# A change to a kernel

A Trainium2 kernel in raw Bass. Each change is traced through the code before it is run; then its result is given, and at the end why.

## The inputs

From the reference program:

~~~python
D_MODEL = 1024
BATCH = 1
SEQ = 1024
DEPTH = 1
DEC_BATCH = 8
DEC_SEQ = 16
PAST_LEN = 512
CHUNK = 64
RET_HEADS = 4
RET_DK = D_MODEL // RET_HEADS
RET_DV = D_MODEL // RET_HEADS
HG_DK = 128
HG_HEADS = D_MODEL // HG_DK
HG_DV = D_MODEL // HG_HEADS
HG_BLOCK = 16
D_FF = 4 * D_MODEL
ROPE_BASE = 10000.0
EPS = 1e-6
RET_QK = RET_HEADS * RET_DK
RET_V = RET_HEADS * RET_DV
HG_QK = HG_HEADS * HG_DK
HG_V = HG_HEADS * HG_DV
IN_SIZES = (RET_QK, RET_QK, RET_V, RET_V, HG_QK, HG_QK, HG_V, HG_V, D_MODEL, D_MODEL)
D_IN = RET_QK * 2 + RET_V * 2 + HG_QK * 2 + HG_V * 2 + D_MODEL * 2
kernel_name = 'retnet_hgrn2_gated_parallel_stream'
_drawn_inputs = setup_inputs
def setup_inputs(seed: int = 0) -> dict:
    key = jax.random.key(seed)
    ks = jax.random.split(key, 16)
    f32 = jnp.float32
    nrm = lambda k, shape, s: jax.random.normal(k, shape, f32) * s
    return {
        'x_prompt': nrm(ks[0], (BATCH, SEQ, D_MODEL), 1.0),
        'x_sample': nrm(ks[1], (DEC_BATCH, DEC_SEQ, D_MODEL), 1.0),
        'state_ret': nrm(ks[2], (DEPTH, DEC_BATCH, RET_HEADS, RET_DK, RET_DV), 0.5),
        'state_hgrn': nrm(ks[3], (DEPTH, DEC_BATCH, HG_HEADS, HG_DK, HG_DV), 0.5),
        'lb_logits': nrm(ks[4], (DEPTH + 1, HG_QK), 0.5),
        'w_in': nrm(ks[5], (DEPTH, D_MODEL, D_IN), D_MODEL ** -0.5),
        'w_a': nrm(ks[6], (DEPTH, RET_V, D_MODEL), RET_V ** -0.5),
        'w_b': nrm(ks[7], (DEPTH, HG_V, D_MODEL), HG_V ** -0.5),
        'w_out': nrm(ks[8], (DEPTH, D_MODEL, D_MODEL), D_MODEL ** -0.5),
        'w_up': nrm(ks[9], (DEPTH, D_MODEL, D_FF), D_MODEL ** -0.5),
        'w_down': nrm(ks[10], (DEPTH, D_FF, D_MODEL), D_FF ** -0.5),
        'g_pre_mix': 1.0 + nrm(ks[11], (DEPTH, D_MODEL), 0.05),
        'g_post_mix': 1.0 + nrm(ks[12], (DEPTH, D_MODEL), 0.05),
        'g_pre_ffn': 1.0 + nrm(ks[13], (DEPTH, D_MODEL), 0.05),
        'g_post_ffn': 1.0 + nrm(ks[14], (DEPTH, D_MODEL), 0.05),
    }
def setup_inputs(seed=0):
    import zlib
    import numpy as np
    out = dict(_drawn_inputs(seed))
    spreads = {}
    factors = {}
    for name, (base, spread) in spreads.items():
        noise = np.random.default_rng([zlib.crc32(name.encode()), seed]).standard_normal(out[name].shape)
        drawn = base * np.exp(spread * noise) if base else spread * noise
        out[name] = __import__('jax').numpy.asarray(drawn.astype(out[name].dtype))
    for name, factor in factors.items():
        out[name] = (out[name] * factor).astype(out[name].dtype)
    return out
~~~

## The kernel

This version passes the check below. Parts that the changes do not touch are left out, as marked.

~~~python
import concourse.bass as bass
from concourse import mybir
from contextlib import ExitStack
F32 = mybir.dt.float32
F32R = mybir.dt.float32r
U32 = mybir.dt.uint32
ALU = mybir.AluOpType
ACT = mybir.ActivationFunctionType
P = 128
D = 1024
KT = D // P
TP = 1024
NS, TS = 8, 16
T = TP + NS * TS
NT = T // P
NTP = TP // P
CH = T // 3
NC = 3
TPC = NT // NC
RH, RD = 4, 256
HH, HD = 8, 128
# ... lines 22 to 44 left out
def program(nc, a, o, scr):
    ctx = ExitStack()
    with ctx:
        def sem(name):
            return ctx.enter_context(nc.semaphore(name))
        def sb(name, shape, dt=F32, stack=ctx):
            return stack.enter_context(nc.sbuf_tensor(name, shape, dt))
# ... lines 52 to 57 left out
        WRAW = [sb(f"WRAW{i}", [P, 1024]) for i in range(2)]
        WHI = [sb(f"WHI{i}", [P, KT, P], F32R) for i in range(2)]
        WLO = [sb(f"WLO{i}", [P, KT, P], F32R) for i in range(2)]
        ident = sb("ident", [P, P])
        gcol = sb("gcol", [P, 2, KT])
        mhalf = sb("mhalf", [P, 1])
        LB = sb("LB", [P, 2, HH])
        LBM = sb("LBM", [P, HH])
        LBC = sb("LBC", [P, 2, HH])
        ssc = sb("ssc", [P, 2 * NT])
        msc = sb("msc", [P, 2 * NT])
        rsc = sb("rsc", [P, 2 * NT])
        dss, dms, drs = sb("dss", [P, 2 * NT]), sb("dms", [P, NT]), sb("drs", [P, NT])
# ... lines 71 to 76 stand in the diff
        TM = [sb(f"TM{i}", [P, 4, P], F32, p0) for i in range(2)]
        SQJ = sb("SQJ", [P, D], F32, p0)
        p0.close()
        pa = ExitStack()
        ZST = [sb(f"ZST{i}", [P, T], F32, pa) for i in range(2)]
        KVT = [sb(f"KVT{i}", [P, 2, 256], F32, pa) for i in range(2)]
        ATT = [sb(f"ATT{i}", [P, P], F32, pa) for i in range(2)]
        SQ = sb("SQ", [P, 2, CH], F32, pa)
        SG = sb("SG", [P, 2, CH], F32, pa)
        MS = sb("MS", [P, TPC], F32, pa)
        RST = sb("RST", [P, TPC], F32, pa)
        DG = sb("DG", [P, TPC, P], F32, pa)
        UB = sb("UB", [P, 2, CH], F32, pa)
# ... lines 90 to 96 stand in the diff
        KR = sb("KR", [P, 2, T], F32, pr)
        CS = sb("CS", [P, 2, T], F32, pr)
        RTMP = sb("RTMP", [P, 2, CH], F32, pr)
        PTMP = sb("PTMP", [P, 2, CH], F32, pr)
        ZQ = sb("ZQ", [P, 2, T], F32, pr)
        ZK = sb("ZK", [P, 2, T], F32, pr)
        ZG = [sb(f"ZG{i}", [P, 2, CH], F32, pr) for i in range(2)]
        QX = ZQ
        HC = sb("HC", [P, 4 * P + 12], F32, pr)
        XI = HC[:, 0:2 * P].rearrange("p (a n) -> p a n", a=2)
        DM = HC[:, 2 * P:4 * P].rearrange("p (a n) -> p a n", a=2)
        ZETA, G128, G16 = (HC[:, 4 * P + i:4 * P + i + 1] for i in range(3))
        SR = sb("SR", [P, 2, RD], F32, pr)
        S8B = sb("S8B", [P, 4, 2, RD], F32, pr)
        S8A = ZK[:, :, :].rearrange("p a t -> p (a t)")[:, 0:4 * 2 * RD].rearrange("p (b d e) -> p b d e", b=4, d=2)
        KZ8 = [sb(f"KZ8{i}", [P, RD], F32, pr) for i in range(2)]
        pr.close()
        ph = ExitStack()
        HZ = [sb(f"HZ{i}", [P, T], F32, ph) for i in range(4)]
        FG = HZ[1]
        KE = [sb(f"KE{i}", [P, LEV - 1, CH], F32, ph) for i in range(2)]
        UAX = [sb(f"UAX{i}", [P, CH], F32, ph) for i in range(2)]
        FT = sb("FT", [P, CH], F32, ph)
        KK, PP, RR = (sb(n, [P, T], F32, ph) for n in ("KK", "PP", "RR"))
        QP, KRH = (sb(n, [P, T], F32, ph) for n in ("QP", "KRH"))
        OH = QP
# ... lines 123 to 129 stand in the diff
        ph.close()
        pa.close()
        pb = ExitStack()
        MIX = sb("MIX", [P, KT, T], F32, pb)
        pb1 = ExitStack()
        UR1 = sb("UR1", [P, KT, T], F32, pb1)
        pb1.close()
        sb("hold_wo", [P, 2 * KT * D], F32, pb)
        MG = [sb(f"MG{i}", [P, T], F32, pb) for i in range(2)]
        pb.close()
        pd = ExitStack()
        sb("hold_mix", [P, KT, T], F32, pd)
        WOH, WOL = sb("WOH", [P, KT, D], F32R, pd), sb("WOL", [P, KT, D], F32R, pd)
# ... lines 143 to 170 left out
        class Heads:
            def __init__(self, k):
# ... lines 173 to 177 left out
                self.t_full, self.kv = sem(f"{k}_t_full"), sem(f"{k}_kv")
                self.sc, self.att = sem(f"{k}_sc"), sem(f"{k}_att")
                self.o_full, self.o_ev = sem(f"{k}_o_full"), sem(f"{k}_o_ev")
                self.st_full, self.st_ev = sem(f"{k}_st_full"), sem(f"{k}_st_ev")
                self.kz8 = sem(f"{k}_kz8")
                self.sq, self.rb, self.ms = sem(f"{k}_sq"), sem(f"{k}_rb"), sem(f"{k}_ms")
                self.sg, self.w_ok, self.u_ok = sem(f"{k}_sg"), sem(f"{k}_w_ok"), sem(f"{k}_u_ok")
# ... lines 185 to 187 left out
        R, H = Heads("r"), Heads("h")
# ... lines 189 to 210 left out
        def z_block(n):
            if n < 32:
                h, j = divmod(n, 8)
                return (j // 2) * D + h * RD + (j % 2) * P, n
            if n < 40:
                h, j = divmod(n - 32, 4)
                return (4 + j) * D + h * HD, n
            i, j = divmod(n - 40, HG_BLOCKS)
            if i < 6 and j < 4:
                return (4 + j) * D + (i + 2) * HD, 40 + 4 * i + j
# ... lines 221 to 248 left out
        def ret_mixed(e):
            e.wait_ge(R.att, 9 * RH + 1)
        def ret_done(e):
            e.wait_ge(R.u_st, 16 * 3 * RH + 16)
            e.wait_ge(R.sr_st, 16 * RH + 16)
            for s in R.s8_st:
                e.wait_ge(s, 32 * RH + 16)
        def hg_done(e):
            e.wait_ge(H.u_st, 16 * 3 * HH + 16)
            e.wait_ge(H.sr_st, 16 * HH + 16)
            e.wait_ge(H.s8_st[0], 16 * HH + 16)
# ... lines 260 to 263 left out
        def _(sp):
# ... lines 265 to 277 left out
            def rows(tt, dst, s):
# ... lines 279 to 281 left out
            def store_u(h, c):
                sp.wait_ge(H.u_ok, 3 * h + c + 2)
                sp.dma_start(us[KT + h, :, c * CH:(c + 1) * CH], UB[:, 0, :]).then_inc(H.u_st, 16)
            for tt in range(2):
                rows(tt, XR[tt], x_in[tt])
# ... lines 287 to 289 left out
            for tt in range(2, NT):
                rows(tt, XR[tt], x_in[tt])
# ... lines 292 to 298 left out
            sp.dma_start(RM[:, :], a["c_rows"]).then_inc(c_in2, 16)
# ... lines 300 to 305 left out
            for h in range(RH):
                for j in range(8):
# ... lines 308 to 310 left out
                    if j == 0:
                        z_stored(n - 1)
                        if h:
                            sp.wait_ge(R.o_ev, 9 * h + 1)
                            sp.wait_ge(R.u_ok, 3 * h + 1)
                            sp.wait_ge(R.st_ev, 16 * h + 1)
# ... lines 317 to 336 left out
                    for c in range(NC):
                        if j == (4, 5, 7)[c]:
# ... lines 339 to 342 left out
                            sp.dma_start(us[2 * h:2 * h + 2, :, c * CH:(c + 1) * CH].rearrange("e p t -> p e t"),
                                         UB[:, :, :]).then_inc(R.u_st, 16)
                sp.wait_ge(R.st_ev, 16 * h + 9)
                sp.dma_start(o["ret_p"][0, 0, h].rearrange("(d p) e -> p d e", p=P), SR[:, :, :]).then_inc(R.sr_st, 16)
                sp.wait_ge(R.st_ev, 16 * h + 17)
                for g, t8 in enumerate((S8A, S8B[:, :, :, :])):
# ... lines 349 to 354 left out
            def load_ua():
# ... lines 356 to 360 left out
                for c in (1, 2):
                    cs = slice(c * CH, (c + 1) * CH)
# ... lines 363 to 368 left out
            for h in range(HH):
                for j in range(HG_BLOCKS):
# ... lines 371 to 381 left out
                    if j == HG_BLOCKS - 1:
                        sp.wait_ge(H.att, 9 * h + 10)
                        if h < HH - 1:
# ... lines 385 to 391 left out
                sp.wait_ge(H.st_ev, 16 * h + 9)
                sp.dma_start(o["hg_p"][0, 0, h], SH[:, :]).then_inc(H.sr_st, 16)
                sp.wait_ge(H.st_ev, 16 * h + 17)
# ... lines 395 to 414 left out
            for t in range(NT):
                if t >= 2:
                    sp.wait_ge(d_x1, t - 1)
                rows(t, XI2[t % 2], xi_in[t % 2])
# ... lines 419 to 455 left out
            sp.wait_ge(H.sr_st, 16 * HH + 16)
            sp.wait_ge(H.s8_st[0], 16 * HH + 16)
        @block.tensor
        def _(pe):
# ... lines 460 to 469 left out
            def gemm(n, m, p, c, first=False, w=None, part=range(KT), beside=None):
# ... lines 471 to 474 left out
                s = slice(c * CH, (c + 1) * CH)
# ... lines 476 to 483 left out
            for s in (R.rb, H.rb, R.st_full, H.st_full):
# ... lines 485 to 494 left out
            pe.wait_ge(n_xh, 2 * NT)
            pe.wait_ge(n_xl, 2 * NT)
            gemm(0, 0, 0, NC - 1, first=True)
            for c in range(NC):
                gemm(1, 0, 1, c)
            with pe.Fori(1, 4) as m:
                for p in range(2):
                    for c in range(NC):
                        gemm(2 * m + p, m, p, c)
            def ret_a(h, t):
                s = slice(t * P, (t + 1) * P)
                if t == 0:
# ... lines 507 to 513 stand in the diff
                for e in range(2):
                    last = pe.transpose(PT[:, (2 + e) * P:(3 + e) * P], KR[:, e, s], ident[:, :])
                last.then_inc(R.t_full, 1)
                pe.wait_ge(R.att, 9 * h + t + 1)
                pe.matmul(PSC[:, 0:P], KR[:, 0, s], QR[:, 0, s], start=True, stop=False)
                pe.matmul(PSC[:, 0:P], KR[:, 1, s], QR[:, 1, s], start=False, stop=True).then_inc(R.sc, 1)
            def ret_b(h, t):
                s = slice(t * P, (t + 1) * P)
                kv, at = KVT[t % 2], ATT[t % 2]
                pe.wait_ge(R.kv, 9 * h + t + 2)
                pe.wait_ge(R.att, 9 * h + t + 2)
                pe.wait_ge(R.o_ev, 9 * h + t + 1)
                pe.wait_ge(R.st_ev, 16 * h + t + 1)
                for e in range(2):
                    es = slice(e * P, (e + 1) * P)
                    last = pe.matmul(PO[:, es], kv[:, 0, es], at[:, :], start=(e == 0), stop=(t == 0), skip_group_check=True)
                    if 0 < t < NT - 1:
                        for d in range(2):
                            last = pe.matmul(PO[:, es], SR[:, d, es], QX[:, d, s], start=False, stop=(d == 1), skip_group_check=True)
                last.then_inc(R.o_full, 1)
                for d in range(2):
                    last = pe.matmul(PST[:, d * RD:(d + 1) * RD], kv[:, 1, d * P:(d + 1) * P], kv[:, 0, :],
                                     start=(d == 0), stop=(d == 1), skip_group_check=True)
                last.then_inc(R.st_full, 1)
            def stream_out(h, b, e):
                st = S8A[:, b, :, :] if b < 4 else S8B[:, b - 4, :, :]
                if b == 0 and e == 0:
                    pe.wait_ge(R.o_ev, 9 * h + NT)
                    pe.wait_ge(R.s8_in[0], 32 * h + 32)
                    pe.wait_ge(R.s8_in[1], 32 * h + 32)
                for d in range(2):
                    pe.matmul(PO[:, e * P + b * TS:e * P + (b + 1) * TS], st[:, d, e * P:(e + 1) * P],
                              QX[:, d, TP + b * TS:TP + (b + 1) * TS], start=(b + d + e == 0), stop=False,
                              skip_group_check=True)
            def ret_b8(h):
# ... lines 549 to 566 stand in the diff
                    last = pe.matmul(PO[:, es], kv[:, 0, es], at[:, :], start=False, stop=True, skip_group_check=True)
                last.then_inc(R.o_full, 1)
            def head_sum(K, h, c, ne):
                pe.wait_ge(K.sq, 3 * h + c + 1)
                pe.wait_ge(K.w_ok, 3 * h + c + 1)
                if c == 2:
                    pe.wait_ge(K.st_ev, 16 * h + 17)
                for r in range(TPC):
                    for e in range(ne):
                        last = pe.matmul(PRB[:, r:r + 1], SQ[:, e, r * P:(r + 1) * P], ones[:, 0:1],
                                         start=(e == 0), stop=(e == ne - 1))
                last.then_inc(K.rb, 1)
            def head_spread(K, h, c):
                pe.wait_ge(K.dg, 3 * h + c + 1)
                pe.matmul(PRB[:, 0:CH], ones[:, :], DG[:, :, :].rearrange("p r t -> p (r t)"),
                          start=True, stop=True).then_inc(K.rbb, 1)
            with pe.Fori(0, RH) as h:
                for s in range(RET_SLOTS):
                    j, c = divmod(s, NC)
                    gemm(8 + 8 * h + j, 4 + 4 * h + j // 2, j % 2, c,
                         beside=(lambda b: stream_out(h, b, 0)) if s == RA + NT else None)
                    for i in range(NC):
                        if s == R_NORM[i]:
                            head_sum(R, h, i, 2)
                        if s == R_NORM[i] + 1:
                            head_spread(R, h, i)
                    for t in range(NT):
                        if s == RA + t:
                            ret_a(h, t)
                        if s == RA + 1 + t:
                            ret_b(h, t) if t < NT - 1 else ret_b8(h)
            def hg_a(h, t):
                s = slice(t * P, (t + 1) * P)
                c, r = divmod(t, TPC)
# ... lines 601 to 607 stand in the diff
                pe.wait_ge(H.kv, 9 * h + t + 1)
                pe.wait_ge(H.att, 9 * h + t + 1)
                pe.transpose(PT[:, 0:P], HZ[2][:, s], ident[:, :])
                pe.transpose(PT[:, P:2 * P], KRH[:, s], ident[:, :]).then_inc(H.t_full, 1)
                pe.matmul(PSC[:, 0:64], KK[:, s], HZ[0][:, t * P:(t + 1) * P:2], start=True, stop=True,
                          skip_group_check=True)
                kt = slice(r * P, (r + 1) * P)
                qt = slice(r * 64, (r + 1) * 64)
                last = pe.matmul(PSC[:, 64:192].rearrange("p (l n) -> p l n", l=2), KE[c % 2][:, 0, kt],
                                 QE[c % 2][:, 0:2, qt], start=True, stop=True, skip_group_check=True)
                for l in range(2, LEV if t < NT - 1 else LEVS):
                    last = pe.matmul(PSC[:, 64 + 64 * l:128 + 64 * l], KE[c % 2][:, l - 1, kt], QE[c % 2][:, l, qt],
                                     start=True, stop=True, skip_group_check=True)
                last.then_inc(H.sc, 1)
            def hg_b(h, t):
                s = slice(t * P, (t + 1) * P)
                kv, at = KVT[t % 2], ATT[t % 2]
                pe.wait_ge(H.kv, 9 * h + t + 2)
                pe.wait_ge(H.att, 9 * h + t + 2)
                pe.wait_ge(H.o_ev, 9 * h + t + 1)
                pe.wait_ge(H.st_ev, 16 * h + t + 1)
                if t == NT - 1:
                    pe.wait_ge(H.s8_in[0], 16 * h + 16)
                last = pe.matmul(PO[:, 0:P], kv[:, 0, 0:P], at[:, :], start=True, stop=(t == 0), skip_group_check=True)
                if 0 < t < NT - 1:
                    last = pe.matmul(PO[:, 0:P], SH[:, :], QP[:, s], start=False, stop=True, skip_group_check=True)
                if t == NT - 1:
                    for b in range(NS):
                        last = pe.matmul(PO[:, b * TS:(b + 1) * TS], SH8[:, b, :], QP[:, TP + b * TS:TP + (b + 1) * TS],
                                         start=False, stop=(b == NS - 1), skip_group_check=True)
                last.then_inc(H.o_full, 1)
# ... lines 639 to 654 stand in the diff
            pe.wait_ge(R.w_ok, 3 * RH + 1)
            def hg_pair(i):
                for u in range(2):
                    h = 2 * i + u
                    for s in range(HG_SLOTS):
                        j, c = divmod(s, NC)
                        jj = HG_BLOCKS * u + j
                        gemm(40 + 10 * i + jj, 20 + 5 * i + jj // 2, jj % 2, c)
                        for x in range(NC):
                            if s == H_NORM[x]:
                                head_sum(H, h, x, 1)
                            if s == H_NORM[x] + 1:
                                head_spread(H, h, x)
# ... lines 668 to 671 left out
            with pe.Fori(0, HH // 2) as i:
# ... lines 673 to 684 left out
                            for c in range(NC):
                                gemm(NRB + 2 * i + p, None, p, c)
                else:
                    for n in range(NRB + KT + 2, NB1):
                        for c in range(NC):
                            gemm(n, None, n % 2, c, w=w_item(n))
            def up(g, b, c):
                s = slice(c * CH, (c + 1) * CH)
                for k in range(KT):
                    pe.matmul(psum[c][:, 0:CH], WHI[b % 2][:, k, :], XH[:, k, s], start=(k == 0), stop=False)
                    pe.matmul(psum[c][:, 0:CH], WHI[b % 2][:, k, :], XL[:, k, s], start=False, stop=False)
                    last = pe.matmul(psum[c][:, 0:CH], WLO[b % 2][:, k, :], XH[:, k, s], start=False, stop=(k == KT - 1))
# ... lines 697 to 703 stand in the diff
            pe.wait_ge(H.w_ok, 3 * HH + 1)
            for t in range(NT + 2):
                if t < NT:
                    s = slice(t * P, (t + 1) * P)
                    pe.wait_ge(sp_hi, 6 * KT + KT * (t // TPC + 1))
                    pe.wait_ge(sp_lo, 6 * KT + KT * (t // TPC + 1))
                    if t == 1:
                        pe.wait_ge(ev, NC * NB1 - 1)
                    if t == 2:
                        pe.wait_ge(ev, NC * NB1)
                    if t >= 2:
                        pe.wait_ge(d_x1, t - 1)
                    for q in range(2):
                        bank = row_bank(t, q)
                        ns = slice(512 * q, 512 * (q + 1))
                        for k in range(KT):
                            pe.matmul(bank[:, :], XH[:, k, s], WOH[:, k, ns], start=(k == 0), stop=False)
                            pe.matmul(bank[:, :], XH[:, k, s], WOL[:, k, ns], start=False, stop=False)
                            last = pe.matmul(bank[:, :], XL[:, k, s], WOH[:, k, ns], start=False, stop=(k == KT - 1))
# ... lines 723 to 735 left out
            def mlp(g, first):
# ... lines 737 to 744 left out
                for t in range(NT):
                    s = slice(t * P, (t + 1) * P)
                    pe.wait_ge(f_ul, 12 * g + 10 + t // TPC)
                    for q in range(2):
                        x = 2 * t + q
                        bank = psum[3 + x % 5]
                        ns = slice(512 * q, 512 * (q + 1))
# ... lines 752 to 755 left out
                        for k in range(4):
                            pe.matmul(bank[:, :], UH[:, k, s], WDH[:, k, ns], start=(k == 0), stop=False)
                            pe.matmul(bank[:, :], UH[:, k, s], WDL[:, k, ns], start=False, stop=False)
                            last = pe.matmul(bank[:, :], UL[:, k, s], WDH[:, k, ns], start=False, stop=(k == 3))
# ... lines 760 to 764 left out
        def _(act):
            ch = Chain(act, act_ch)
            def copy(dst, src):
                return act.activation(dst, src, ACT.Copy)
# ... lines 769 to 792 left out
            for tt in range(NT + 1):
                if tt < NT - 1:
                    first_sq(tt + 1)
                if tt < NT:
# ... lines 797 to 799 left out
                    act.activation(HR[tt % 2][:, :], XR[tt][:, :], ACT.Copy, scale=rsc[:, tt:tt + 1]).then_inc(n_hr, 1)
# ... lines 801 to 808 left out
            for s in (R.kv, R.o_ev, R.kz8, H.kv, H.o_ev, H.kz8):
# ... lines 810 to 820 left out
                    evac(n, 0, n, c, first=True)
            with act.Fori(1, 4) as m:
                for p in range(2):
                    for c in range(NC):
                        block_slot(2 * m + p, m, p, c)
            def kv_ret(h, t):
                act.wait_ge(R.t_full, 9 * h + t + 1)
                act.wait_ge(R.st_full, 16 * h + (t if t >= 2 else 1))
                if t == 0:
                    act.wait_ge(R.in_[3], 16 * h + 16)
                if t < NT - 1:
                    copy(KVT[t % 2][:, 0, :], PT[:, 0:RD])
# ... lines 833 to 843 stand in the diff
                act.wait_ge(K.rb, 3 * h + c + 1)
                act.activation(SQ[:, 0:ne, :], src, ACT.Square).then_inc(K.sq, 1)
                act.wait_ge(g_in, g_v)
                act.wait_ge(K.u_ok, 3 * h + c + 1)
                act.activation(SG[:, 0:ne, :], gate, ACT.Sigmoid).then_inc(K.sg, 1)
            with act.Fori(0, RH) as h:
                for s in range(RET_SLOTS):
                    j, c = divmod(s, NC)
                    block_slot(8 + 8 * h + j, 4 + 4 * h + j // 2, j % 2, c)
                    for t in range(NT):
# ... lines 854 to 866 stand in the diff
                            if i == 1:
                                g_v = 16 * h + 16
                            head_sq(R, h, i, 2, QX[:, :, i * CH:(i + 1) * CH], ZG[i % 2][:, :, :], R.g_in[i % 2], g_v)
            ret_mixed(act)
            def kv_hg(h, t):
                act.wait_ge(H.t_full, 9 * h + t + 1)
                act.wait_ge(H.st_full, 10 * h + (t if t >= 2 else 1))
                if t < NT - 1:
                    copy(KVT[t % 2][:, :, 0:P], PT[:, 0:2 * P].rearrange("p (a d) -> p a d", a=2)).then_inc(H.kv, 1)
# ... lines 876 to 882 stand in the diff
                act.wait_ge(H.in_[1], 16 * h + 16)
                act.activation(FG[:, :], HZ[1][:, :], ACT.Sigmoid).then_inc(H.f_ok, 1)
            def piece(i):
                c, k = divmod(i % (3 * KT), KT)
                cs = slice(c * CH, (c + 1) * CH)
                if i < 3 * KT:
                    act.wait_ge(ua_in[c], 48 if c else 64)
                    copy(XH[:, k, cs], UA[c][k]).then_inc(sp_hi, 1)
                else:
                    act.wait_ge(ur1_in[k], 16)
                    copy(XH[:, k, cs], UR1[:, k, cs]).then_inc(sp_hi, 1)
            def hg_pair(i, last):
# ... lines 895 to 922 left out
            with act.Fori(0, HH // 2 - 1) as i:
                hg_pair(i, False)
            hg_pair(HH // 2 - 1, True)
# ... lines 926 to 1011 left out
        def _(dve):
# ... lines 1013 to 1018 left out
            def norm_ms(tt):
                dve.wait_ge(n_ss, tt + 1)
                dve.tensor_scalar(msc[:, tt:tt + 1], ssc[:, tt:tt + 1], 1.0 / D, EPS, ALU.mult, ALU.add).then_inc(n_ms, 1)
# ... lines 1022 to 1026 left out
            def norm_cols(tt, tm, which, t):
# ... lines 1028 to 1036 left out
                for g in range(2):
                    dve.wait_ge(n_xh, 2 * tt + g + 1)
                    ks, ts = slice(4 * g, 4 * g + 4), slice(t * P, (t + 1) * P)
# ... lines 1040 to 1043 left out
            dve.tensor_tensor(LB[:, :, :], LB[:, :, :], LBM[:, :].unsqueeze(1).to_broadcast([P, 2, HH]),
# ... lines 1045 to 1056 left out
            ch(dve.tensor_tensor(LBM[:, :], LB[:, 0, :], LB[:, 1, :], ALU.add))
            ch(dve.reciprocal(LBM[:, :], LBM[:, :]))
            ch(dve.tensor_tensor(LBC[:, 0, :], LB[:, 0, :], LBM[:, :], ALU.mult))
            ch(dve.tensor_scalar(LBC[:, 1, :], LBC[:, 0, :], -1.0, 1.0, ALU.mult, ALU.add))
            ch(dve.memset(ones[:, :], 1.0))
            ch.reset()
            for s in (R.att, R.st_ev, R.ms, R.u_ok, R.w_ok, H.att, H.st_ev, H.ms, H.u_ok, H.w_ok):
# ... lines 1064 to 1068 left out
            def norm_sum(K, h, c, width):
                dve.wait_ge(K.rb, 3 * h + c + 2)
                dve.tensor_scalar(MS[:, :], PRB[:, 0:TPC], 1.0 / width, EPS, ALU.mult, ALU.add).then_inc(K.ms, 1)
# ... lines 1072 to 1074 left out
            def gated(K, h, c, ne, src):
                dve.wait_ge(K.gt, 3 * h + c + 1)
                dve.wait_ge(K.rbb, 3 * h + c + 1)
                dve.tensor_tensor(SG[:, 0:ne, :], SG[:, 0:ne, :],
                                  PRB[:, 0:CH].unsqueeze(1).to_broadcast([P, ne, CH]), ALU.mult).then_inc(K.w_ok, 1)
                dve.wait_ge(K.w_ok, 3 * h + c + 2)
                dve.wait_ge(K.u_st, 48 * h + 16 * c + 16)
                dve.tensor_tensor(UB[:, 0:ne, :], SG[:, 0:ne, :], src, ALU.mult).then_inc(K.u_ok, 1)
            def rotate_q(h, c):
                s = slice(c * CH, (c + 1) * CH)
# ... lines 1085 to 1090 left out
                ch(dve.tensor_tensor(QR[:, 1, s], RTMP[:, 0, :], RTMP[:, 1, :], ALU.add))
# ... lines 1092 to 1098 left out
            def rotate_k0(c):
                s = slice(c * CH, (c + 1) * CH)
# ... lines 1101 to 1104 left out
            with dve.Fori(0, RH) as h:
                for s in range(RET_SLOTS):
# ... lines 1107 to 1110 left out
                    for i in range(NC):
                        if s == R_NORM[i]:
                            norm_sum(R, h, i, RD)
# ... lines 1114 to 1125 left out
                    for t in range(NT):
                        if s == RA + t:
                            dve.wait_ge(R.sc, 9 * h + t + 1)
                            dve.wait_ge(R.st_full, 16 * h + (t if t >= 2 else 1))
                            dve.tensor_tensor(ATT[t % 2][:, :], PSC[:, 0:P], DM[:, t // NTP, :], ALU.mult).then_inc(R.att, 1)
                        if s == RA + 1 + t and t < NT - 1:
                            dve.wait_ge(R.st_full, 16 * h + t + 2)
                            pst = PST[:, :].rearrange("p (d e) -> p d e", d=2)
                            if t == 0:
                                dve.wait_ge(R.sr_st, 16 * h + 16)
                                dve.tensor_copy(SR[:, :, :], pst).then_inc(R.st_ev, 1)
                            else:
                                dve.wait_ge(R.st_ev, 16 * h + t + 1)
                                dve.scalar_tensor_tensor(SR[:, :, :], SR[:, :, :], G128, pst, ALU.mult, ALU.add)\
                                   .then_inc(R.st_ev, 1)
# ... lines 1141 to 1150 stand in the diff
                s = slice(c * CH, (c + 1) * CH)
                if part == 0:
                    ch(dve.tensor_copy(PP[:, s], FG[:, s]))
                for l in (range(0, 3), range(3, LEV))[part]:
                    w = 1 << l
                    n = CH if l < LEVS or c < NC - 1 else CH - P
                    v = lambda x: x[:, c * CH:c * CH + n].rearrange("p (g a w) -> p g a w", a=2, w=w)
                    q = QE[c % 2][:, l, 0:n // 2].rearrange("p (g w) -> p g w", w=w)
                    pp = v(PP)
                    if l:
                        dve.tensor_tensor(q, v(HZ[0])[:, :, 1, :], pp[:, :, 1, :], ALU.mult)
                    else:
# ... lines 1163 to 1168 left out
            def weights(h, t):
                dve.wait_ge(H.sc, 9 * h + t + 1)
                dve.wait_ge(H.st_full, 10 * h + (t if t >= 2 else 1))
                at = ATT[t % 2]
                ch(dve.tensor_tensor(at[:, :].rearrange("p (g a) -> p a g", a=2),
                                     PSC[:, 0:P].rearrange("p (a g) -> p a g", a=2), MB[:, :, :], ALU.mult))
                for l in range(1, LEV if t < NT - 1 else LEVS):
                    w = 1 << l
                    src = PSC[:, 64 + 64 * l:128 + 64 * l]
# ... lines 1178 to 1182 left out
                last.then_inc(H.att, 1)
            def forget(h):
                dve.wait_ge(H.f_ok, h + 1)
                ch(dve.tensor_scalar(FG[:, :], FG[:, :], LBC[:, 1, bass.ds(h, 1)], LBC[:, 0, bass.ds(h, 1)],
                                     ALU.mult, ALU.add))
                ch(dve.tensor_scalar(KK[:, :], FG[:, :], -1.0, 1.0, ALU.mult, ALU.add))
                dve.sem_inc(H.fk, 1)
                dve.wait_ge(H.in_[0], 16 * h + 16)
            def piece(i):
                dve.wait_ge(sp_hi, i + 1)
                c, k = divmod(i % (3 * KT), KT)
                cs = slice(c * CH, (c + 1) * CH)
                src = UA[c][k] if i < 3 * KT else UR1[:, k, cs]
                dve.tensor_tensor(XL[:, k, cs], src, plain(XH[:, k, cs]), ALU.subtract).then_inc(sp_lo, 1)
            def hg_pair(i, final):
                for u in range(2):
                    h = 2 * i + u
                    end = final and u == 1
                    for s in range(HG_SLOTS):
# ... lines 1202 to 1206 left out
                        for x in range(NC):
                            if s == H_NORM[x]:
                                norm_sum(H, h, x, HD)
# ... lines 1210 to 1216 left out
                            weights(h, s - HA)
                        if s > HA and s - HA - 1 < NT:
                            t = s - HA - 1
                            if t < NT - 1:
                                dve.wait_ge(H.st_full, 10 * h + t + 2)
                                if t == 0:
                                    dve.wait_ge(H.sr_st, 16 * h + 16)
                                    dve.tensor_copy(SH[:, :], PST[:, 0:P]).then_inc(H.st_ev, 1)
                                else:
                                    dve.wait_ge(H.st_ev, 16 * h + t + 1)
                                    e = (t + 1) * P - 1
                                    dve.scalar_tensor_tensor(SH[:, :], SH[:, :], PP[:, e:e + 1], PST[:, 0:P],
# ... lines 1229 to 1240 stand in the diff
                            prep_q(h + 1, 0, s - HG_SLOTS + 2)
                        if end and s >= HG_SLOTS - 2:
                            for x in range(KT):
                                piece(KT * (s - HG_SLOTS + 2) + x)
                    ch.reset()
                if final:
                    for x in range(KT):
                        piece(2 * KT + x)
                else:
                    wlo_block(51 + 10 * i, 1)
            ret_done(dve)
            wlo_block(41, 1)
# ... lines 1253 to 1256 left out
            with dve.Fori(0, HH // 2 - 1) as i:
                hg_pair(i, False)
            hg_pair(HH // 2 - 1, True)
# ... lines 1260 to 1264 left out
            for k in range(2 * KT):
# ... lines 1266 to 1272 left out
                for c in range(NC):
                    s = slice(c * CH, (c + 1) * CH)
# ... lines 1275 to 1277 left out
                    else:
                        ch(dve.tensor_tensor(MG[k % 2][:, s], psum[c][:, 0:CH], MG[k % 2][:, s], ALU.mult))
                        dve.tensor_tensor(MIX[:, k - KT, s], MIX[:, k - KT, s], MG[k % 2][:, s], ALU.add).then_inc(ev, 1)
# ... lines 1281 to 1288 left out
            for t in range(NT + 2):
                if t < NT:
                    dve.wait_ge(d_ss, t + 1)
                    ch(dve.tensor_tensor(dss[:, 2 * t:2 * t + 1], dss[:, 2 * t:2 * t + 1], dss[:, 2 * t + 1:2 * t + 2], ALU.add))
                    dve.tensor_scalar(dms[:, t:t + 1], dss[:, 2 * t:2 * t + 1], 1.0 / D, EPS, ALU.mult, ALU.add).then_inc(d_ms, 1)
# ... lines 1294 to 1297 left out
                    for q in range(2):
                        ns = slice(512 * q, 512 * (q + 1))
                        ch(dve.scalar_tensor_tensor(X1R[t % 2][:, ns], row_bank(t, q)[:, :], drs[:, t:t + 1],
                                                    GB[:, ns], ALU.mult, ALU.mult))
                    dve.tensor_tensor(X1R[t % 2][:, :], X1R[t % 2][:, :], XI2[t % 2][:, :], ALU.add).then_inc(d_x1, 1)
# ... lines 1303 to 1313 left out
            def finish(t):
                dve.wait_ge(y_ss, t + 1)
                dve.tensor_scalar(yms[:, t:t + 1], yss[:, t:t + 1], 1.0 / D, EPS, ALU.mult, ALU.add).then_inc(y_ms, 1)
# ... lines 1317 to 1322 left out
                dve.tensor_tensor(OF[t % 2][:, :], OF[t % 2][:, :], X1F[t % 2][:, :], ALU.add).then_inc(y_ok, 1)
            def mlp(g, last):
# ... lines 1325 to 1332 left out
                for b in range(4):
                    for c in range(NC):
# ... lines 1335 to 1344 left out
                        us_ = slice(c * CH, (c + 1) * CH)
# ... lines 1346 to 1349 left out
                for x in range(2 * NT):
                    t, q = divmod(x, 2)
                    ns = slice(512 * q, 512 * (q + 1))
                    dve.wait_ge(dn, 18 * g + x + 2)
                    dve.tensor_tensor(ACC[:, t, ns], ACC[:, t, ns], psum[3 + x % 5][:, :], ALU.add).then_inc(dn_ev, 1)
# ... lines 1355 to 1361 left out
        def _(pool):
# ... lines 1363 to 1371 left out
            def gate(K, h, c, ne, g):
                pool.wait_ge(K.sg, 3 * h + c + 1)
                pool.tensor_tensor(SG[:, 0:ne, :], SG[:, 0:ne, :], g, ALU.mult).then_inc(K.gt, 1)
# ... lines 1375 to 1379 left out
            with pool.Fori(0, RH) as h:
                pool.wait_ge(R.in_[1], 16 * h + 16)
                pool.wait_ge(R.att, 9 * h + 1)
                for c in range(NC):
                    s = slice(c * CH, (c + 1) * CH)
# ... lines 1385 to 1387 left out
                    last = pool.tensor_tensor(KR[:, 1, s], PTMP[:, 0, :], PTMP[:, 1, :], ALU.add)
# ... lines 1389 to 1399 left out
            def prep_k(h, c):
                s = slice(c * CH, (c + 1) * CH)
# ... lines 1402 to 1425 left out
            def hg_head(h, last):
                prep_k(h, 1)
                pool.wait_ge(H.att, 9 * h + 4)
# ... lines 1429 to 1431 left out
                if not last:
                    pool.wait_ge(H.fk, h + 2)
                    pool.wait_ge(H.att, 9 * h + 10)
# ... lines 1435 to 1439 left out
            with pool.Fori(0, HH - 1) as h:
                hg_head(h, False)
            hg_head(HH - 1, True)
# ... lines 1443 to 1460 left out
_OUTS = [("y_p", (1, TP, D)), ("y_s", (NS, TS, D)), ("ret_p", (1, 1, RH, RD, RD)), ("hg_p", (1, 1, HH, HD, HD)),
         ("ret_s", (1, NS, RH, RD, RD)), ("hg_s", (1, NS, HH, HD, HD))]
def shape_tables(np):
    f = np.float32
    inv = (f(10000.0) ** (-np.arange(0, RD, 2, dtype=f) / f(RD))).astype(f)
    pos = np.concatenate([np.arange(TP), PAST + np.arange(NS * TS) % TS]).astype(f)
    ang = (inv[:, None] * pos[None, :]).astype(f)
    rope = np.stack([np.cos(ang), np.sin(ang)], axis=1).astype(f)
    gam = np.log(1.0 - np.exp(np.linspace(np.log(1.0 / 32), np.log(1.0 / 512), RH))).astype(f).astype(np.float64)
    i = np.arange(P)
    ret = np.zeros((RH, P, 4 * P + 12), f)
    for h in range(RH):
        lg = gam[h]
        ret[h, :, 0:P] = np.exp((i + 1) * lg)[None]
        ret[h, :, P:2 * P] = np.exp((i % TS + 1) * lg)[None]
        m, n = i[:, None], i[None, :]
        ret[h, :, 2 * P:3 * P] = np.where(m // 64 <= n // 64, np.exp(np.abs(n - m) * lg), 0) * RD ** -0.5
        ret[h, :, 3 * P:4 * P] = np.where(m // TS == n // TS, np.exp(np.abs(n - m) * lg), 0) * RD ** -0.5
# ... lines 1479 to 1486 stand in the diff
        t = np.arange(64) // w * 2 * w + w + np.arange(64) % w
        mask[:, l] = (i[:, None] // w == t[None, :] // w - 1)
    base = np.zeros((P, 2, 64), f)
# ... lines 1490 to 1496 stand in the diff
    import concourse.bacc as _bacc
    from concourse import mybir as _mybir
    from concourse.bass_utils import run_bass_kernel_spmd as _run
    nc = _bacc.Bacc("TRN2", target_bir_lowering=False, num_devices=1)
    data = {n: _np.ascontiguousarray(inputs[n]) for n in _INS}
    data["g_pre_cols"] = _np.ascontiguousarray(
        _np.stack([inputs["g_pre_mix"], inputs["g_pre_ffn"]]).reshape(2, KT, P).transpose(2, 0, 1))
    data["lb_cols"] = _np.ascontiguousarray(_np.asarray(inputs["lb_logits"]).reshape(2, HH, P).transpose(2, 0, 1))
    data.update(shape_tables(_np))
    arrays, a, o = {}, {}, {}
    for name, x in data.items():
        arrays[f"in_{name}"] = x
# ... lines 1509 to 1516 left out
~~~

## The check

Each version is built for the chip and then run in the instruction-level simulator with its race detector on. The run must end, and the outputs must be finite and agree with the reference within bounds. A version can fail by a data race, a semaphore race, a deadlock, NaN or inf, wrong values, a read of memory that it has not written, or a refusal by the build. The simulator fills memory that was never written with NaN and refuses most reads of bytes that still belong to an earlier tile.

## Change 1, to the kernel above

~~~diff
--- before.py
+++ after.py
@@ -71,6 +71,8 @@
         yss, yms, yrs = (sb(n, [P, NT]) for n in ("yss", "yms", "yrs"))
         psum = [ctx.enter_context(nc.psum_tensor(f"bank{i}", [P, 512], F32)) for i in range(8)]
         PT, PSC, PRB, PO, PST = psum[3], psum[4], psum[5], psum[6], psum[7]
+        STREAMS = [(2 * j + b, b, j) for b in range(2) for j in range(4)]
+        PS4 = (PT, PSC, PRB, PST)
         p0 = ExitStack()
         XR = [sb(f"XR{i}", [P, D], F32, p0) for i in range(NT)]
         HR = [sb(f"HR{i}", [P, D], F32, p0) for i in range(2)]
@@ -90,7 +92,7 @@
         ones = sb("ones", [P, P], F32, pa)
         MK = sb("MK", [P, LEV, 64], U32, pa)
         MB = sb("MB", [P, 2, 64], F32, pa)
-        RM = sb("RM", [P, NS], F32, pa)
+        RM = sb("RM", [P, 2], F32, pa)
         pr = ExitStack()
         ZV = sb("ZV", [P, 2, T], F32, pr)
         QR = sb("QR", [P, 2, T], F32, pr)
@@ -123,7 +125,7 @@
         QE = [sb(f"QE{i}", [P, LEV, CH // 2], F32, ph) for i in range(2)]
         SH = sb("SH", [P, HD], F32, ph)
         SH8 = sb("SH8", [P, NS, HD], F32, ph)
-        KM8 = [(SQ, SG, UB)[b // 3][:, 1, (b % 3) * HD:(b % 3 + 1) * HD] for b in range(NS)]
+        KM8 = [SQ[:, 1, b * HD:(b + 1) * HD] for b in range(2)]
         URAW = sb("URAW", [P, CH], F32, ph)
         UA = [[HZ[k // NC][:, k % NC * CH:(k % NC + 1) * CH] for k in range(KT - 1)] + [URAW[:, :]]] + \
             [[KE[i][:, k, :] for k in range(LEV - 1)] + [UAX[i][:, :], HZ[2][:, (i + 1) * CH:(i + 2) * CH]] for i in range(2)]
@@ -507,7 +509,8 @@
                     pe.wait_ge(R.in_[2], 16 * h + 16)
                     pe.wait_ge(R.q_ok, h + 1)
                     pe.wait_ge(R.k_ok, h + 1)
-                    pe.wait_ge(R.kz8, 8 * h + 1)
+                    pe.wait_ge(R.kz8, 2 * h + 1)
+                    pe.wait_ge(R.st_ev, 16 * h + 1)
                 pe.wait_ge(R.kv, 9 * h + t + 1)
                 for e in range(2):
                     pe.transpose(PT[:, e * P:(e + 1) * P], ZV[:, e, s], ident[:, :])
@@ -549,18 +552,23 @@
                 kv, at = KVT[0], ATT[0]
                 pe.wait_ge(R.kv, 9 * h + NT + 1)
                 pe.wait_ge(R.st_ev, 16 * h + NT)
-                for b in range(NS):
-                    stream_out(h, b, 1)
-                    bank = (PST, PRB)[b % 2]
-                    pe.wait_ge(R.kz8, 8 * h + b + 2)
-                    if b == 1:
-                        pe.wait_ge(R.w_ok, 3 * h + 3)
-                    if b >= 2:
-                        pe.wait_ge(R.st_ev, 16 * h + 8 + b)
+                pe.wait_ge(R.kz8, 2 * h + 3)
+                pe.wait_ge(R.att, 9 * h + NT + 1)
+                pe.wait_ge(R.w_ok, 3 * h + 3)
+                def stream_state(r):
                     for d in range(2):
-                        last = pe.matmul(bank[:, d * RD:(d + 1) * RD], KZ8[b % 2][:, d * P:(d + 1) * P], kv[:, 0, :],
-                                         start=(d == 0), stop=(d == 1), skip_group_check=True)
-                    last.then_inc(R.st_full, 1)
+                        for j in range(4):
+                            if r and d == 0:
+                                pe.wait_ge(R.st_ev, 16 * h + 10 + j)
+                            g = slice(32 * j, 32 * j + 32)
+                            last = pe.matmul(PS4[j][:, d * RD:(d + 1) * RD], KZ8[r][g, d * P:(d + 1) * P], kv[g, 0, :],
+                                             start=(d == 0), stop=(d == 1), skip_group_check=True)
+                            if d == 1:
+                                last.then_inc(R.st_full, 1)
+                for r in range(2):
+                    for b in range(r, NS, 2):
+                        stream_out(h, b, 1)
+                    stream_state(r)
                 pe.wait_ge(R.att, 9 * h + NT + 1)
                 for e in range(2):
                     es = slice(e * P, (e + 1) * P)
@@ -601,7 +609,8 @@
                 if t == 0:
                     pe.wait_ge(H.in_[2], 16 * h + 16)
                     pe.wait_ge(H.fk, h + 1)
-                    pe.wait_ge(H.kz8, 8 * h + 1)
+                    pe.wait_ge(H.kz8, 2 * h + 1)
+                    pe.wait_ge(H.st_ev, 16 * h + 1)
                 if r == 0:
                     pe.wait_ge(H.q_ok, 3 * h + c + 1)
                     pe.wait_ge(H.k_ok, 3 * h + c + 1)
@@ -639,16 +648,15 @@
                 if t < NT - 1:
                     pe.matmul(PST[:, 0:P], kv[:, 1, 0:P], kv[:, 0, 0:P], start=True, stop=True).then_inc(H.st_full, 1)
                     return
-                pe.wait_ge(H.kz8, 8 * h + 9)
-                for b in range(NS):
-                    if b == 4:
-                        pe.wait_ge(H.w_ok, 3 * h + 3)
-                    last = pe.matmul((PST, PRB)[b // 4][:, b % 4 * P:(b % 4 + 1) * P], KM8[b], kv[:, 0, 0:P],
-                                     start=True, stop=True, skip_group_check=True)
-                    if b % 4 == 3:
-                        last.then_inc(H.st_full, 1)
+                pe.wait_ge(H.kz8, 2 * h + 3)
+                pe.wait_ge(H.w_ok, 3 * h + 3)
+                for b, r, j in STREAMS:
+                    g = slice(32 * j, 32 * j + 32)
+                    last = pe.matmul(PS4[j][:, r * P:(r + 1) * P], KM8[r][g, :], kv[g, 0, 0:P], start=True, stop=True,
+                                     skip_group_check=True)
+                last.then_inc(H.st_full, 2)
             pe.wait_ge(R.kv, 9 * RH + 1)
-            pe.wait_ge(R.kz8, 8 * RH + 1)
+            pe.wait_ge(R.kz8, 2 * RH + 1)
             pe.wait_ge(R.att, 9 * RH + 1)
             pe.wait_ge(R.o_ev, 9 * RH + 1)
             pe.wait_ge(R.st_ev, 16 * RH + 1)
@@ -697,7 +705,7 @@
                 last.then_inc(mm, 1)
             pe.wait_ge(w_lo, W_OUT + KT)
             pe.wait_ge(H.kv, 9 * HH + 1)
-            pe.wait_ge(H.kz8, 8 * HH + 1)
+            pe.wait_ge(H.kz8, 2 * HH + 1)
             pe.wait_ge(H.att, 9 * HH + 1)
             pe.wait_ge(H.o_ev, 9 * HH + 1)
             pe.wait_ge(H.st_ev, 16 * HH + 1)
@@ -833,11 +841,9 @@
                     act.activation(KVT[t % 2][:, 1, :], PT[:, RD:2 * RD], ACT.Copy, scale=ZETA).then_inc(R.kv, 1)
                 else:
                     copy(KVT[t % 2][:, 0, :], PT[:, 0:RD]).then_inc(R.kv, 1)
-            def kz_ret(h, streams):
-                for b in streams:
-                    if b >= 2:
-                        act.wait_ge(R.st_full, 16 * h + 8 + b)
-                    act.activation(KZ8[b % 2][:, :], PT[:, RD:2 * RD], ACT.Copy,
+            def kz_ret(h):
+                for b in range(2):
+                    act.activation(KZ8[b][:, :], PT[:, RD:2 * RD], ACT.Copy,
                                    scale=HC[:, 4 * P + 3 + b:4 * P + 4 + b]).then_inc(R.kz8, 1)
             def head_sq(K, h, c, ne, src, gate, g_in, g_v):
                 act.wait_ge(K.o_ev, 9 * h + TPC * c + TPC + 1)
@@ -854,13 +860,11 @@
                         if s == RA + t:
                             kv_ret(h, t)
                         if s == RA + 1 + t:
-                            if t == NT - 1:
-                                kz_ret(h, range(2, NS))
                             act.wait_ge(R.o_full, 9 * h + t + 1)
                             copy(QX[:, :, t * P:(t + 1) * P],
                                  PO[:, 0:RD].rearrange("p (e t) -> p e t", e=2)).then_inc(R.o_ev, 1)
                     if s == RA + NT - 1:
-                        kz_ret(h, range(2))
+                        kz_ret(h)
                     for i in range(NC):
                         if s == R_NORM[i] - 1:
                             g_v = 32 * h + (16, 16, 32)[i]
@@ -876,7 +880,7 @@
                 else:
                     copy(KVT[t % 2][:, 0, 0:P], PT[:, 0:P]).then_inc(H.kv, 1)
             def kz_hg(h):
-                for b in range(NS):
+                for b in range(2):
                     act.activation(KM8[b], PT[:, P:2 * P], ACT.Copy, scale=RM[:, b:b + 1]).then_inc(H.kz8, 1)
             act.wait_ge(c_in2, 64)
             def forget(h):
@@ -1141,10 +1145,10 @@
                         if s == RA + 1 + t and t == NT - 1:
                             dve.wait_ge(R.s8_in[0], 32 * h + 32)
                             dve.wait_ge(R.s8_in[1], 32 * h + 32)
-                            for b in range(NS):
+                            for y, (b, r, q) in enumerate(STREAMS):
                                 st = S8A[:, b, :, :] if b < 4 else S8B[:, b - 4, :, :]
-                                dve.wait_ge(R.st_full, 16 * h + b + 10)
-                                dve.scalar_tensor_tensor(st, st, G16, (PST, PRB)[b % 2][:, :].rearrange(
+                                dve.wait_ge(R.st_full, 16 * h + y + 10)
+                                dve.scalar_tensor_tensor(st, st, G16, PS4[q][:, :].rearrange(
                                     "p (d e) -> p d e", d=2), ALU.mult, ALU.add).then_inc(R.st_ev, 1)
                 ch.reset()
             def prep_q(h, c, part):
@@ -1229,12 +1233,12 @@
                                                              ALU.mult, ALU.add).then_inc(H.st_ev, 1)
                             else:
                                 dve.wait_ge(H.s8_in[0], 16 * h + 16)
-                                for b in range(NS):
+                                for y, (b, r, q) in enumerate(STREAMS):
                                     e = TP + (b + 1) * TS - 1
-                                    if b % 4 == 0:
-                                        dve.wait_ge(H.st_full, 10 * h + b // 4 + 10)
+                                    if y == 0:
+                                        dve.wait_ge(H.st_full, 10 * h + 11)
                                     dve.scalar_tensor_tensor(SH8[:, b, :], SH8[:, b, :], PP[:, e:e + 1],
-                                                             (PST, PRB)[b // 4][:, b % 4 * P:(b % 4 + 1) * P], ALU.mult, ALU.add).then_inc(H.st_ev, 1)
+                                                             PS4[q][:, r * P:(r + 1) * P], ALU.mult, ALU.add).then_inc(H.st_ev, 1)
                         if s >= HG_SLOTS - 2 and not end:
                             if s == HG_SLOTS - 2:
                                 forget(h + 1)
@@ -1479,8 +1483,8 @@
         ret[h, :, 4 * P] = np.exp((P - 1 - i) * lg) * RD ** -0.5
         ret[h, :, 4 * P + 1] = np.exp(P * lg)
         ret[h, :, 4 * P + 2] = np.exp(TS * lg)
-        for b in range(NS):
-            ret[h, :, 4 * P + 3 + b] = np.where(i // TS == b, np.exp((TS - 1 - i % TS) * lg), 0) * RD ** -0.5
+        for b in range(2):
+            ret[h, :, 4 * P + 3 + b] = np.where(i // TS % 2 == b, np.exp((TS - 1 - i % TS) * lg), 0) * RD ** -0.5
     mask = np.zeros((P, LEV, 64), np.uint32)
     for l in range(LEV):
         w = 1 << l
@@ -1490,7 +1494,7 @@
     base[np.arange(0, P, 2), 0, np.arange(64)] = 1
     for a in range(2):
         base[2 * np.arange(64) + a, 1, np.arange(64)] = 1
-    rows = (i[:, None] // TS == np.arange(NS)[None]).astype(f)
+    rows = (i[:, None] // TS % 2 == np.arange(2)[None]).astype(f)
     return {"c_rope": rope, "c_ret": ret, "c_mask": mask, "c_base": base, "c_rows": rows, "c_ident": np.eye(P, dtype=f)}
 def kernel(**inputs):
     import numpy as _np
~~~

### Trace

1. Hunks in order.
- Names: `STREAMS` gives (0,0,0),(2,0,1),(4,0,2),(6,0,3),(1,1,0),(3,1,1),(5,1,2),(7,1,3). `PS4` is banks 3, 4, 5 and 7.
- `RM` shrinks to [P,2]. `KM8` becomes two slices of `SQ[:, 1, ...]`.
- `ret_a`: `R.kz8` goes to 2 per head, and a wait on `R.st_ev` is added.
- `ret_b8`: row-group matmuls of 32 partitions into four banks, in two rounds.
- `hg_a` gets the same wait changes. `hg_b` issues eight 32-row matmuls and one increment of 2. The phase-end waits are rescaled.
- ACT: `kz_ret` and `kz_hg` write two tiles. DVE: both stream loops follow `STREAMS`.
- Tables: `c_ret` columns and `c_rows` become parity masks.

2. Is the algebra right? Stream b owns rows 16b..16b+15. Stream 5 is (5,1,2): group rows 64..95, parity 1, so rows 80..95 survive, and 5*16 = 80. Stream 0 keeps rows 0..15 of 0..31, and stream 7 keeps 112..127. The other 16 rows are finite values times zero. The decay `(TS - 1 - i % TS)` does not depend on the stream. `HC` columns 4P+3 and 4P+4 are exactly what `kz_ret` reads. The values match the old per-stream masks.

3. Operand legality. `KZ8[r][g, d*P:(d+1)*P]` is [32,128] and `kv[g, 0, :]` is [32,256]. Both start at 32j, and the output is 128 partitions by 256 fp32, half a bank. The Trainium skill's TensorE page allows row tiles starting at 0, 32, 64 and 96, so group 3 is legal there. `KM8[r][g, :]` is [32,128] against `kv[g, 0, 0:P]`, also [32,128].

4. Do different row tiles share a bank? The Trainium skill's PSUM page says that two row tiles writing one bank collide. Group j always writes `PS4[j]`: group 0 bank 3, group 1 bank 4, group 2 bank 5, group 3 bank 7. The d=0 and d=1 writes come from the same row tile. The full-height matmuls between rounds go to `PO`, bank 6, so there is no overlap among tiles.

5. Earlier readers of the four banks in retention, h=0, NT=9.
- PT: `kv_ret(h, 8)` brings `R.kv` to 10, and PE waits 9h+NT+1 = 10. The two mask copies bring `R.kz8` from 1 to 3, and PE waits 2h+3 = 3.
- PSC: the ninth `R.att` gives 10, and PE now waits 10 before the writes.
- PRB: `R.w_ok` 3h+3 = 3 means that norms c=0 and c=1 were consumed. `head_sum` for c=2 waits `K.st_ev` 16h+17.
- PST: eight prompt updates give `R.st_ev` = 9, and PE waits 16h+NT = 9.
All four are covered.

6. `R.st_full` sequence. It starts at 1 and has 9 after the prompt. Round 0 increments on d=1 for j=0..3, giving 10..13, and round 1 gives 14..17. DVE waits 16h+y+10: y=0 needs 10, y=3 needs 13, y=4 needs 14, y=7 needs 17. Matmuls finish in program order by the TensorE page, so bank j's d=0 is also complete. The total is 16 per head, which keeps the ACT waits of 16h+1 and 16h+t valid.

7. Round 1 overwrites a bank that DVE reads. The wait `R.st_ev, 16*h + 10 + j` at d=0: DVE's y=j makes 1+8+j+1 = 10+j. j=0 needs 10 and j=3 needs 13. The d=1 write to bank j follows in the same queue. DVE's y=0..3 need only round 0, already issued, so no cycle forms.

8. Could DVE update a state before PE has read the old one? e=0 reads happen beside the gemm in slot RA+NT, ahead of `ret_b8`. `range(r, NS, 2)` issues `stream_out` for 0,2,4,6 before round 0, and 1,3,5,7 before round 1. DVE touches exactly those sets after the matching increments. The start flag is true only for b=d=e=0, outside this loop, so the new order leaves accumulation in `PO` intact.

9. Is moving the `R.w_ok` wait earlier a deadlock risk? It formerly stood before the b=1 matmul, whose result the DVE stream loop needed. So norm c=1 had to precede that loop on DVE and its spread had to precede on PE. The wait now stands a few matmuls earlier, and none of those matmuls feeds that norm.

10. KZ8 reuse. Removed: the ACT waits for b>=2. Each tile is now written once per head. The next write follows `kv_ret(h+1, 0)` with `R.st_full` at least 16(h+1)+1, which is head h's last increment. The same wait covers the stream-state matmuls' reads of `KVT[0]`; its last reads, by the closing `PO` matmuls, are covered by ACT's wait on `R.o_full` 9h+t+1 at t=8.

11. The next head's PT and PSC writes. `ret_a(h, 0)` waits `R.st_ev, 16*h + 1`, which for h=1 is 17, all eight stream updates read. ACT's PT reads are closed by `R.kz8` 2h+1 = 3. After retention PE waits `R.st_ev` 16*RH+1 and `R.kz8` 2*RH+1 = 9, and ACT makes 1+8 = 9.

12. HGRN part. Before the eight matmuls PE has `H.kv` 9h+10, `H.att` 9h+10, `H.st_ev` 16h+9, `H.kz8` 2h+3 and `H.w_ok` 3h+3, which close PT, PSC, PST and PRB. Columns are r*P, within 256. The second start clears bank bits, not data, and nothing accumulates, so parity 0 results survive.

13. `last.then_inc(H.st_full, 2)`: 1+8+2 = 11, and DVE waits 10h+11. No printed wait needs 10h+10; the next head's smallest is 10h+11. Is an increment of 2 allowed? The Trainium skill's main page says that compute semaphores increment by 1, in a line contrasting them with the DMA's 16. No page shows a refusal of an amount of 2, so some build risk remains.

14. `KM8` in SQ. Columns 0..255 of `SQ[:, 1]` fit in CH=384. HGRN's `head_sq` has ne=1 and writes only `SQ[:, 0:1]`; `head_sum` reads index 0. Retention's last reads of SQ precede HGRN's `H.t_full` in PE order, and ACT reaches `KM8` only after that. Reuse by the next head follows `H.st_full` 10(h+1)+1. SG and UB are no longer borrowed.

15. `hg_a(h, 0)` waits `H.st_ev` 16h+1 and `H.kz8` 2h+1. DVE makes 16 per head and ACT makes 2. The later phase waits `H.kz8` 2*HH+1 = 17, met by 1+16. Those waits precede the reuse of banks 3 to 7 in the printed code.

16. `RM` is filled from `c_rows`, now [128,2], with the matching shape; `rows` broadcasts to two columns. The kernel-side shape declaration is left out, but `arrays` is built from `data`. Tensors after it move down by at most 24 bytes. With LEV=7, UR1 ends inside KK about 352 bytes before PP, so the shift alone does not bring a new tensor under it.

17. SP stores both state halves after `st_ev` 16h+17, which covers all eight updates whatever their order.

18. Weighing: no printed line gives a race, a missing count or a wrong mask. The riskiest new access is round 1's write into a bank that DVE just read, closed by `pe.wait_ge(R.st_ev, 16 * h + 10 + j)`. What remains is a builder objection to partition 96 or to the increment of 2. The forecast is a pass.

Verdict before the run: it passes the check (chance of passing: 82 in 100).

### Result

The version passed the check. It also gave the right result on a Trainium2 chip.

## Why change 1 passed

A near version failed with a data race:

~~~text
RaceCondition: Single-core race (core 0)
WRITE(ZK) without proper synchronization with prior op READ(ZK) which is PE instruction #1233, but this WRITE is only synchronized with PE instructions through #1229.
Prior Instruction I-2213 :  PE Matmult out=[dt.float32@bank6_set+128:[[512, 128], [1, 16]]] in=[dt.float32@ZQ_set+1024:[[2304, 128], [1, 16]], dt.float32@ZK_set+128:[[2304, 128], [1, 128]]] start_tensor_calc=False stop_tensor_calc=False tile_size=(128, 128) tile_position=(0, 0) 
[cut]
~~~

From that version to this one:

~~~diff
--- before.py
+++ after.py
@@ -566,8 +566,8 @@
                             if d == 1:
                                 last.then_inc(R.st_full, 1)
-                stream_state(0)
-                for b in range(NS):
-                    stream_out(h, b, 1)
-                stream_state(1)
+                for r in range(2):
+                    for b in range(r, NS, 2):
+                        stream_out(h, b, 1)
+                    stream_state(r)
                 pe.wait_ge(R.att, 9 * h + NT + 1)
                 for e in range(2):
~~~

The rule comes from the code: the semaphore that frees DVE to update a state must rise after PE's last read of the old state. In `ret_b8`, `stream_state(r)` raises `R.st_full`, and DVE then rewrites `st` in place. The e=1 reads of that state are `stream_out(h, b, 1)`.

The passing version runs `for b in range(r, NS, 2)` before `stream_state(r)`. Streams 0, 2, 4 and 6 are read before 10..13, and 1, 3, 5 and 7 before 14..17. `STREAMS` has DVE update those same sets under 16h+y+10. The e=0 reads come earlier, beside the gemm. The Trainium skill's TensorE page says that matmuls complete in program order, so the later increment covers the reads.

The near version ran `stream_state(0)` first. The message names the pair's read: output `bank6_set+128` is `PO` for b=0, e=1. `ZQ_set+1024` is `QX` at TP, and `ZK_set+128` is `S8A` (a view of `ZK`), stream 0, d=0, columns 128 on. The write to ZK was ordered only through #1229, and the read is #1233. That write is likely DVE's y=0 update, since its instruction is not printed.

Row tiles keep separate banks: group j writes only `PS4[j]`. Round 1 waits for `16 * h + 10 + j` before overwriting.

The trace in hindsight. The forecast was right. Step 8 decided it: it paired the even and odd `stream_out` reads with the two rounds and with the DVE order, which is the exact place where the near version raced. Recounting gives `R.st_full` 10..17, `R.st_ev` 10+j, `H.st_full` 11, and about 352 bytes in step 16. Step 9 leans on the norm slots and step 14 on the place of `kz_hg`, both in left-out lines. The result settles the doubts left in steps 13 and 18: the build accepted the increment of 2 and row tiles at partition 96, and the chip run gave the right result.

To carry over. When stream updates are grouped so that one engine rewrites state in place, check for each stream that every read of the old state is issued before the matmul whose increment frees the update. Check also that the updater takes the streams in the order in which the increments release them.
